# A change to a kernel

A Trainium2 kernel in raw Bass. Each change is traced through the code before it is run; then its result is given, and at the end why.

## The inputs

From the reference program:

~~~python
D_MODEL = 2048
BATCH = 1
SEQ = 256
DEPTH = 2
CHUNK = 64
Q_BLOCK = 128
N_A = DEPTH // 2
N_B = DEPTH - N_A
PLE_DIM = 256
RMS_EPS = 1e-6
NEG_INF = -1e30
SB_HEAD_DIM = 128
SB_HEADS = D_MODEL // SB_HEAD_DIM
SB_WIDTH = SB_HEADS * SB_HEAD_DIM
QK_NOPE_DIM = 128
QK_ROPE_DIM = 64
V_HEAD_DIM = 128
MLA_HEADS = D_MODEL // V_HEAD_DIM
Q_LORA_RANK = D_MODEL // 4
KV_LORA_RANK = D_MODEL // 4
MLA_WIDTH = MLA_HEADS * V_HEAD_DIM
QK_HEAD_DIM = QK_NOPE_DIM + QK_ROPE_DIM
ROPE_THETA = 10000.0
DEPTH_2 = 1
MIX_WIDTH = D_MODEL
ATTN_WIDTH = MIX_WIDTH // 2
CONV_WIDTH = MIX_WIDTH - ATTN_WIDTH
N_HEADS = 8
HEAD_DIM = ATTN_WIDTH // N_HEADS
QK_DIM = HEAD_DIM // 2
CONV_K = 3
D_FF = ((8 * D_MODEL + 3 * 256 - 1) // (3 * 256)) * 256
N_BUCKETS = 32
MAX_DISTANCE = 128
NORM_EPS = 1e-6
SUBLN_EPS = 1e-5
IN_COLS = 3 * ATTN_WIDTH + 3 * CONV_WIDTH
_drawn_inputs = setup_inputs
def setup_inputs(seed=0):
    out = dict(first_inputs(seed))
    for name, value in second_inputs(seed + 1).items():
        if name != "x":
            out[name + "_2"] = value
    return out
def setup_inputs(seed=0):
    import zlib
    import numpy as np
    out = dict(_drawn_inputs(seed))
    spreads = {}
    factors = {'lambda_q2_2': 8.0,
     'lambda_k2_2': 8.0,
     'subln_gain_2': 31.068,
     'conv_norm_gain_2': 22.538,
     'norm_ffn_post_2': 2.675,
     'lambda_q1_2': 64.0,
     'lambda_k1_2': 8.0}
    for name, (base, spread) in spreads.items():
        noise = np.random.default_rng([zlib.crc32(name.encode()), seed]).standard_normal(out[name].shape)
        drawn = base * np.exp(spread * noise) if base else spread * noise
        out[name] = __import__('jax').numpy.asarray(drawn.astype(out[name].dtype))
    for name, factor in factors.items():
        out[name] = (out[name] * factor).astype(out[name].dtype)
    return out
~~~

## The kernel

This version passes the check below. Parts that the changes do not touch are left out, as marked.

~~~python
import itertools
import math
from collections import deque
from contextlib import ExitStack
from dataclasses import dataclass, field
import numpy as np
import concourse.bass as bass
from concourse import mybir
F32 = mybir.dt.float32
F32R = mybir.dt.float32r
BF16 = mybir.dt.bfloat16
ALU = mybir.AluOpType
ACT = mybir.ActivationFunctionType
AX = mybir.AxisListType
P = 128
S = 256
D = 2048
KD = D // P
ROWS = [("pre0", 16), ("pre1", 16), ("mixpre", 16), ("post0", 16), ("post1", 16), ("kv", 16), ("mixpost", 16),
        ("ffnpre", 16), ("ffnpost", 16), ("ckv", 4), ("cq", 4), ("cw0", 8), ("cw1", 8), ("cw2", 8), ("cn", 8),
        ("sub", 1)]
GCOL = {n: sum(r for _, r in ROWS[:i]) for i, (n, r) in enumerate(ROWS)}
NROW2 = sum(r for _, r in ROWS) - P
NRAW = 3
NSPL = 4
AHEAD = 4
NEAR = 9
CH = 1024
CONST = ["ident", "tri", "ones", "perm", "mask", "cos", "sin", "negones"]
CW = {"cos": 256, "sin": 256}
NCST = sum(CW.get(n, P) for n in CONST)
OUTB = ((0, 4), (4, 4), (8, 4), (12, 2), (14, 2))
OUTB2 = ((0, 4), (4, 2), (6, 4), (10, 4), (14, 2))
RESB = ((0, 1), (1, 1)) + tuple((c, 2) for c in range(2, KD, 2))
YPARTS = ((0, 0, 1024), (0, 1024, 2048), (1, 0, 1024), (1, 1024, 1536), (1, 1536, 2048))
APART = (("mixpost", 7),)
XPARTS = ((0, 2), (2, 4), (4, 6), (6, 8), (8, 12), (12, 16))
QBLOCKS_B = ((0, slice(0, P)), (P, slice(P, 384)))
FIRST = (("x", 0), ("w", 0), ("x", 1), ("w", 1), ("w", 2), ("x", 2), ("x", 3))
QBLOCKS = ((0, P), (P, 384))
class Signals:
    def __init__(self):
        self.count, self.when, self.final = {}, {}, False
    def begin(self, final):
        self.count, self.final = {}, final
    def ev(self, sem, *names, by=1):
        n = self.count.get(sem, 0) + by
        self.count[sem] = n
        for name in names:
            self.when[name] = (sem, n)
        return sem, by
    def now(self, sem):
        return sem, self.count.get(sem, 0)
    def at(self, *name):
        return self.when[name] if self.final else None
class Waits:
    def __init__(self, e):
        self.e, self.seen = e, {}
    def wait_ge(self, *tokens):
        for token in tokens:
            if token is not None and self.seen.get(token[0], 0) < token[1]:
                self.seen[token[0]] = token[1]
                self.e.wait_ge(*token)
class Blank:
    def _none(self, *a, **kw):
        return self
# ... lines 67 to 102 left out
    def pairs(self):
        return (self.nt + 1) // 2
    def width(self, p):
        return min(2, self.nt - 2 * p)
class Plan:
    def __init__(self):
        self.steps, self.made = [], set()
        self.fg, self.bg = deque(), deque()
        self.groups, self.chunks = {}, []
        self.bank = {}
        self.ring = 0
        self.split = self.split_lo = 0
    def put(self, kind, *args, makes=()):
        self.steps.append((kind, *args))
        self.made.update(makes)
# ... lines 118 to 130 left out
    def drain(self, queue):
        while queue:
            self.turn(queue)
    def need(self, name):
        while name not in self.made:
            if not self.fg and not self.bg:
                raise ValueError(f"nothing makes {name}")
            self.turn(self.fg)
            if name not in self.made:
                self.turn(self.bg)
    def take(self, n):
        b = self.ring
        self.ring = (b + n) % 6
        return [(b + i) % 6 for i in range(n)]
    def splits(self, upto, lag=1):
        while self.split <= min(upto, self.total - 1):
            self.put("split_hi", self.split)
            self.split += 1
        while self.split_lo <= min(upto - lag, self.total - 1):
            self.put("split_lo", self.split_lo)
            self.split_lo += 1
    def begin(self, g, banks=None):
        nb = 2 if g.natural else (g.nt + 1) // 2 * (1 if g.one else 2)
        g.banks = banks or self.take(nb)
        g.bank_war = {b: self.bank.get(b) for b in g.banks}
        if g.name in self.groups:
            raise ValueError(f"two groups named {g.name}")
        self.groups[g.name] = g
    def feed(self, g):
        ci = g.fed
        ks = g.kts[ci:ci + (1 if ci < g.ones else g.per)]
        g.fed += len(ks)
        w = g.nt * P
        if g.view:
            parts = [p for j, k in enumerate(ks) for p in g.view(j, k)]
        else:
            parts = [(0, len(ks) * w, g.src[ks[0] * P:(ks[-1] + 1) * P, g.c0:g.c0 + w]
                      .rearrange("(c p) n -> p c n", p=P))]
        i = len(self.chunks)
        self.chunks.append((parts, len(ks) * w))
        g.chunks.append(i)
        if i < NEAR:
            self.splits(i + 1, 0)
        else:
            self.splits(i + min(AHEAD - 1, 2 + (i - NEAR) // 2))
        for k in ks:
            self.need((*g.x, k))
        self.put("chunk", i, g.name, ci, ks, 0)
        self.turn(self.bg)
        self.put("chunk", i, g.name, ci, ks, 1)
        self.turn(self.fg)
        self.turn(self.bg)
    def rest(self, g):
        while g.fed < len(g.kts):
            self.feed(g)
    def dense(self, g, banks=None):
        self.begin(g, banks)
        self.rest(g)
    def evict(self, g):
        kind = "nat" if g.natural else "tmp" if g.tmp else "evict"
        self.put(kind, g.name)
        for b in g.banks:
            self.bank[b] = ("free", g.name, 0 if g.natural else g.banks.index(b) // (1 if g.one else 2))
    def last_chunk(self):
        return ("used", len(self.chunks) - 1)
def build(nc, a, cst, onehot, gains, lams, out):
    ctx = ExitStack()
    with ctx:
        BASE = 16512
        pos = [BASE]
        def at_(name, shape, dt, off):
            return nc.alloc_sbuf_tensor_at(name, shape, dt, offset=off)
        def sb(name, shape, dt=F32):
            n = int(np.prod(shape[1:])) * (2 if dt == BF16 else 4)
            t = at_(name, shape, dt, pos[0])
            pos[0] += (n + 31) // 32 * 32
            return t
        xT = sb("xT", [P, KD, S])
        H = sb("H", [P, KD, 2 * S], F32R)
        R1 = pos[0]
        O = at_("O", [P, KD, 2 * S], F32R, R1)
        SL = [R1 + 32768 + 18432 * s for s in range(2)]
# ... lines 213 to 217 left out
        T = at_("T", [P, KD, S], F32, SL[0])
        PP = at_("PP", [P, KD, S], F32, SL[1])
        RAWL = {"ckv": at_("RAWL0", [P, 4, S], F32, SL[1]), "cq": at_("RAWL1", [P, 4, S], F32, SL[0])}
        GC = at_("GC", [P, 4, S], F32, SL[0] + 12288)
        CT = [at_(f"CT{m}", [P, 4, S], F32, SL[1 - m] + 12288 * (1 - m)) for m in range(2)]
        XNAT = at_("XNAT", [P, 2, D], F32, BASE + 16384)
        GROW = at_("GROW", [P, D], F32, BASE + 32768)
        ACTS = at_("ACTS", [P, 24, 2 * S], F32R, R1)
        T2 = at_("T2", [P, 2, D], F32, R1 + 49152)
        SG = at_("SG", [P, 4, S], F32, R1 + 65536)
        XN = at_("XN", [P, 2, D], F32, SL[0])
        GN = at_("GN", [P, 2, P], F32, SL[1])
        OH = at_("OH", [32, 384], F32, SL[1] + 1024)
        RB = at_("RB", [32, 8], F32, SL[1] + 2560)
        MR = at_("MR", [1, 384], F32, SL[1] + 2592)
        BV = at_("BV", [8, 384], F32, SL[1] + 4128)
        LM = at_("LM", [1, 4, 64], F32, SL[1] + 5664)
        LP = at_("LP", [1, 2, 64], F32, SL[1] + 6688)
        LS = at_("LS", [1, 8], F32, SL[1] + 7200)
        NG = at_("NG", [P, 2, P], F32, SL[1] + 7232)
        pos[0] = R1 + 69632
        L1 = pos[0]
        CKV = sb("CKV", [P, 4, 2 * S], F32R)
        CQ = sb("CQ", [P, 4, 2 * S], F32R)
        RT = at_("RT", [P, 8, S], F32, L1)
        KRAW = at_("KRAW", [P, KD, 64], F32, L1 + 12288)
        KR = sb("KR", [P, S])
        PN = sb("PN", [P, 2, S])
        RAW = sb("RAW", [P, NRAW, CH])
        WH = sb("WH", [P, NSPL, CH], F32R)
        WL = sb("WL", [P, NSPL, CH], F32R)
        CS = sb("CS", [P, NCST])
# ... lines 250 to 255 left out
        GAIN = sb("GAIN", [P, 256])
        NLAM = sb("NLAM", [P, 3])
        EPS = sb("EPS", [P, 1])
        TMP = [sb(f"TMP{i}", [P, 2, S]) for i in range(2)]
        SQ = sb("SQ", [P, 2, S])
        ACC = sb("ACC", [P, 2, S])
        RSX = sb("RSX", [P, S])
        RS = sb("RS", [P, S])
        RC = sb("RC", [P, 2])
# ... lines 265 to 268 left out
        SUMS = sb("SUMS", [P, 2, P], F32R)
        RV, RW = SQ[:, 0, :], SQ[:, 1, :]
        SM = sb("SM", [P, 16])
        TMPG = [sb(f"TMPG{i}", [P, 2, S]) for i in range(2)]
        if pos[0] > 229344:
            raise ValueError(f"SBUF over by {pos[0] - 229344}")
        ps = ctx.enter_context(nc.psum_tensor("ps", [P, 8, 512], F32))
        bvd = nc.dram_tensor("bvd", (8, 384), F32, kind="Internal").ap()
        def sem(name):
            return ctx.enter_context(nc.semaphore(name))
        dense_done, turned, summed_sq, attended = sem("dense_done"), sem("turned"), sem("summed_sq"), sem("attended")
        hi_ready, copied, x_high, squared, act_att = (sem(n) for n in ("hi_ready", "copied", "x_high", "squared",
                                                                      "act_att"))
# ... lines 282 to 289 left out
        ev, at, now = sig.ev, sig.at, sig.now
        def gain(name, c, n=1):
            return GAIN[:, GCOL[name] + c:GCOL[name] + c + n]
        def bc(ap, n=2):
            return ap.unsqueeze(1).broadcast_to([P, n, ap.shape[-1]])
        def backwards(ap):
            dims = [list(d) for d in ap.ap]
            step, n = dims[-1]
            return bass.AP(ap.tensor, ap.offset + step * (n - 1), dims[:-1] + [[-step, n]])
        def twice(ap):
            return ap.rearrange("p (a b c) -> p a b c", a=8, b=2)
        def shared(i):
            k0 = 8 * groups["kr"].chunks.index(i)
            return KRAW[:, k0:k0 + 8, :].unsqueeze(2).broadcast_to([P, 8, 2, 64])
        def halves(ap):
            return ap.rearrange("p (b n) -> p b n", b=2)
        def goal(g, p):
            if g.tmp:
                return TMPG[g.tmp0 + p][:, :, :]
            dst = g.dst[:, 2 * p:2 * p + g.width(p), :]
            return backwards(dst) if g.back else dst
        def blocks_of(norm):
            return OUTB2 if norm == "mixpost" else OUTB
        def apart_block(norm):
            i = LASTSQ[norm]
            return next(f"out2_{n_}" for n_, (t0, _) in enumerate(blocks_of(norm)) if t0 == 2 * i)
        def tiles(t, c):
            return t[:, c:c + 2, :]
        LASTSQ = {"pre0": 7, "post0": 7, "kv": 7, "ckv": 1, "cq": 1, "post1": 7, "mixpre": 7, "conv": 3,
                  "mixpost": 7, "ffnpre": 7}
        NDIM = {"ckv": 512, "cq": 512, "conv": 1024}
        def xbank(c):
            return 7 if c == 1 else 4 + c // 2 % 2
        def ordered(total):
            pl = Plan()
            pl.total = total
            K16 = list(range(KD))
            def task(*units):
                return deque(u if isinstance(u, tuple) else (None, u) for u in units)
            def do(kind, *args, makes=(), frees=(), bank=()):
                def unit():
                    pl.put(kind, *args, *[pl.bank.get(b) for b in bank], makes=makes)
                    for b, name in frees:
                        pl.bank[b] = name
                return unit
            def both(*units):
                def unit():
                    for u in units:
                        u()
                return unit
            def xfetch(c):
                b = xbank(c)
                return do("xfetch", c, bank=sorted({b, xbank(c + 1)}),
                          frees=[(xbank(c + j), ("xcopy", c + j)) for j in range(2)])
            def xgain(c, n=2):
                return do("xgain", c, n, makes=[("h0", c + j) for j in range(n)])
            def square(norm, i):
                return do("square", norm, i, makes=[("sq", norm, i)])
            def addsq(norm, i):
                return do("addsq", norm, i)
            def rstd(norm, cols=False, b=6):
                units = [do("ones", norm, b, bank=[b], frees=[(b, ("rs", norm))]), do("rstd", norm, b,
                                                                                      makes=[("rs", norm)])]
                return units
            def rcols(norm):
                return do("rcols", norm, bank=[7], frees=[(7, ("rc", norm))], makes=[("rc", norm)])
# ... lines 356 to 378 left out
            def att_a(p):
                h0 = 2 * p
                pause = [None] if p == 7 else [None, None]
                return task(
                    do("a_scores", p, bank=[6, 7]), do("a_exp", p), None, do("a_soft", p), do("a_split", p), None, None,
                    do("a_cum", p), *pause,
                    do("a_pv", p, makes=[("pv", "A", p)]),
                    (("g", "A", p // 2), do("gated", "A", p, frees=[(6, ("ogate", "A", p)), (7, ("ogate", "A", p))])),
                    do("gated_low", "A", p, makes=[("o0", h0), ("o0", h0 + 1)]))
            w = a["w_in_a"][0]
            h = ("h0",)
            def head(name, c0, dst, war, **kw):
                g = Group(name, w, c0, 4, K16, H, h, dst=dst, war=war, **kw)
                pl.dense(g)
                if g.natural:
                    pl.need(("rc", "pre0"))
                pl.evict(g)
# ... lines 396 to 416 left out
            def outproj(name, src, kts, xs, x, dst, norm):
                gs = [Group(f"{name}{n_}", src, P * t0, nt, kts, xs, x, per=8 // nt, dst=dst[:, t0:t0 + nt, :],
                            lead=n_ == 1, solo=(norm, t0 // 2) in APART) for n_, (t0, nt) in enumerate(blocks_of(norm))]
                for n_, (t0, nt) in enumerate(blocks_of(norm)):
# ... lines 421 to 439 left out
                    for i in range(t0 // 2, (t0 + nt) // 2):
# ... lines 441 to 443 left out
                        if (norm, i) not in APART:
                            pl.put("tgain", norm, i)
            def residual(norm, war, made):
                units = []
                for n_, (c, n) in enumerate(RESB):
                    u = [do("res", norm, c, n, war)]
                    if n_:
                        c0, n0 = RESB[n_ - 1]
                        u.append(do("res_low", norm, c0, n0, makes=[(*made, c0 + q) for q in range(n0)]))
                    units.append(both(*u))
                units.append(do("res_low", norm, KD - 2, 2, makes=[(*made, KD - 2), (*made, KD - 1)]))
                return units
# ... lines 456 to 460 left out
                def pp(m, banks=None):
                    g = Group(f"pp{l}_{m}", wpp, 512 * m, 4, [0, 1], CQ, ("ptile", l), dst=PP[:, 4 * m:4 * m + 4, :],
                              war=(("pv", "AB"[l], 7),), one=True)
                    pl.dense(g, banks)
                    return g
# ... lines 466 to 481 left out
                def gated(m):
                    if m:
                        pl.evict(gates[m])
                    pl.put("sigm", l, m)
                    made = [[(nextnorm, 4 * m + 2 * n_ + q) for q in range(2)] for n_ in range(2)]
                    war = pl.o_read if l else pl.h_read
                    pl.fg.append(task(do("gupd", l, m), do("next", l, m, 0, war, makes=made[0]),
                                      do("next", l, m, 1, war, makes=[*made[1], ("next", l, m, 1)])))
# ... lines 490 to 506 left out
            wait_next = (("next", 0, 3, 1), None)
            pl.bg.append(task(wait_next, None, both(*rstd("kv")), None, None, None, rcols("kv")))
            pl.fg.append(task(*[do("hb", c, pl.xs_read, makes=[("hb", c), ("hb", c + 1)]) for c in range(0, KD, 2)]))
            def latent(name, src, xs, x, war):
# ... lines 511 to 536 left out
            def att_b(p):
                h0 = 2 * p
                j = p // 2
                return task(
                    (("rope", j), do("b_scores", p, bank=[6, 7])), do("b_soft", p), None, do("b_prob", p), None,
                    do("b_turn", p), None, do("b_pv", p, makes=[("pv", "B", p)]),
                    (("g", "B", j), do("gated", "B", p, pl.hkv_read,
                                       frees=[(6, ("ogate", "B", p)), (7, ("ogate", "B", p))])),
                    do("gated_low", "B", p, makes=[("o1", h0), ("o1", h0 + 1)]))
# ... lines 546 to 551 left out
                def groupb(name, src, xs, x, dst, kts=K4, **kw):
                    g = Group(f"{name}b{j}", src, kw.pop("c0", 512 * j), kw.pop("nt", 4), kts, xs, x, dst=dst, **kw)
                    pl.dense(g)
                    pl.evict(g)
                def group_g():
                    groupb("g", a["w_in_b"][0], O, ("hb",), gT[s], kts=K16, c0=512 + 512 * j, norm="kv", silu=True,
                           war=war)
                    pl.made.add(("g", "B", j))
# ... lines 560 to 565 left out
                def vq(jj, k, j=j):
                    return [(jj * 512, 512, w_uq[k * P:(k + 1) * P, 4 * j:4 * j + 4, 0:128])]
                def vr(jj, k, j=j):
                    return [(jj * 256, 256, w_uq[k * P:(k + 1) * P, 4 * j:4 * j + 4, 128:192])]
# ... lines 570 to 584 left out
            def att_c(hd):
                return task(
                    do("c_scores", hd, bank=[6, 7]), do("c_bias", hd), do("c_soft", hd), None, do("c_prob", hd), None, None, None,
                    do("c_turn", hd), None,
                    do("c_pv", hd, makes=[("pv", "C", hd)], frees=[(6, ("ccopy", hd))]),
                    None, do("c_ones", hd), do("c_rstd", hd, frees=[(7, ("cvar", hd))]),
                    do("c_norm", hd, pl.xs_read), do("c_low", hd, makes=[("o2", hd)]))
            def block2(name, c0, **kw):
                g = Group(name, w, c0, 4, K16, H, h, norm="mixpre", **kw)
                pl.dense(g)
                pl.need(("rs", "mixpre"))
                return g
# ... lines 597 to 607 left out
                g = block2(f"hc{m}", 5120 + 512 * m, tmp=True,
                           war=(("conv", 0),) if m else (("gupd", 1, 3),))
                if m:
                    pl.need(("conv", 0, 1))
                pl.evict(g)
                pl.put("cmul", m)
                if m:
                    pl.need(("o2", 3))
                pl.fg.append(task(do("cfir", m, 0, 0), do("cfir", m, 0, 1), both(do("cfir", m, 0, 2), do("cfir", m, 1, 0)),
                                  do("cfir", m, 1, 1), do("cfir", m, 1, 2, makes=[("cfir", m, 1)])))
                g = block2(f"hb{m}", 3072 + 512 * m, tmp=True, war=(("cmul", m),))
                pl.need(("cfir", m, 1))
                pl.evict(g)
                if m == 0:
                    pl.fg.append(task(do("conv", m, 0), do("conv", m, 1, makes=[("conv", 0, 1)])))
            pl.h2_read = pl.last_chunk()
            pl.fg.append(task(do("conv", 1, 0), do("conv", 1, 1, makes=[("conv", 1, 1)]), both(*rstd("conv", b=7)),
                              *[both(*([do("cnorm", c, pl.xs_read)] if c < 8 else []),
                                     *([do("cnorm_low", c - 2, makes=[("o2", 6 + c), ("o2", 7 + c)])] if c else []))
                                for c in range(0, 10, 2)]))
            outproj("out2_", a["w_out_2"][0], K16, O, ("o2",), T, "mixpost")
            pl.drain(pl.bg)
            both(*rstd("mixpost"))()
            pl.put("tgain", "mixpost", 7)
            units = residual("mixpost", pl.h2_read, ("h3",))
            both(*units[0:3])()
            pl.fg.append(task(*units[3:]))
            wg, wu, wdn = a["w_gate_2"][0], a["w_up_2"][0], a["w_down_2"][0]
            acts_war = pl.last_chunk()
            def up(f, f0):
                tiles_ = ("a24",) if f0 else ("a", 0)
                ups = [do("up", f, n_, f - f0, acts_war) for n_ in range(2)]
                low = [do("up_low", f, n_, f - f0, makes=[(*tiles_, 4 * f + 2 * n_ + q) for q in range(2)]
                          + ([("up", f, 1)] if n_ else [])) for n_ in range(2)]
                pl.fg.append(task(ups[0], both(ups[1], low[0]), low[1]))
            g0 = Group("fg0", wg, 0, 4, K16, H, ("h3",), dst=SG, slow=True, late=True)
            u0 = [Group(f"fu0{'ab'[n_]}", wu, 2 * P * n_, 2, K16, H, ("h3",), per=4, tmp=True, tmp0=n_, late=True,
                        war=(("conv", 1),)) for n_ in range(2)]
            pl.begin(g0)
            pl.begin(u0[0])
            pl.bg.append(task((("h3", KD - 1), None),
                              *[both(square("ffnpre", i), *([addsq("ffnpre", i)] if i else [])) for i in range(8)], None, both(*rstd("ffnpre"))))
            for n_ in range(4):
                pl.feed(g0)
                pl.feed(g0)
                if n_ == 3:
                    pl.evict(g0)
                pl.feed(u0[0])
            pl.evict(u0[0])
            pl.dense(u0[1])
            pl.evict(u0[1])
            pl.need(("rs", "ffnpre"))
            pl.put("late_scale", "fg0", "ffnpre", True)
            for g in u0:
                pl.put("late_scale", g.name, "ffnpre", False)
            up(0, 0)
            prev = ("up", 0)
            for part, (f0, f1) in enumerate(((0, 6), (6, 11))):
                for f in range(max(f0, 1), f1):
                    g = Group(f"fg{f}", wg, 512 * f, 4, K16, H, ("h3",), dst=SG, norm="ffnpre", silu=True,
                              war=(("up", f - 1),), lead=f in (1, 6))
                    pl.dense(g)
                    pl.need(("up", f - 1, 1))
                    pl.evict(g)
                    g = Group(f"fu{f}", wu, 512 * f, 4, K16, H, ("h3",), tmp=True, norm="ffnpre",
                              war=(("up", f - 1),))
                    pl.dense(g)
                    pl.evict(g)
                    up(f, f0)
                if part == 0:
                    for m in range(4):
                        g = Group(f"dn0_{m}", wdn, 512 * m, 4, list(range(24)), ACTS, ("a", 0), natural=True,
                                  dst=T2[:, :, 512 * m:512 * m + 512])
                        pl.dense(g, [6, 7] if m == 3 else None)
                        if m < 3:
                            pl.evict(g)
                    acts_war = pl.last_chunk()
            pl.h3_read = pl.groups["fu10"].chunks[-1]
            for m in range(4):
                g = Group(f"dn1_{m}", wdn, 512 * m, 4, list(range(24, 44)), ACTS, ("a24",), natural=True, k0=24,
                          halves=m == 3, onto=m == 3)
                pl.begin(g, [6, 7] if m == 3 else None)
                if m == 0:
                    b0 = (pl.ring + 2) % 6
                    units = [None] * 3
                    for q in range(4):
                        units += [None, do("rows", q, b0, bank=[b0, b0 + 1]), None,
                                  do("rows_out", q, b0, frees=[(b, ("rowed", q)) for b in (b0, b0 + 1)])]
                    pl.bg.append(task(*units))
                pl.rest(g)
                pl.put("down", m)
                for b in g.banks:
# ... lines 700 to 707 left out
        INRSX = ("pre0", "kv", "mixpre", "ffnpre")
        loads = [i for i, (parts, _) in enumerate(chunks) if parts]
        place = {i: n for n, i in enumerate(loads)}
        XHIGH = {"post0": O, "post1": O, "mixpost": H}
        def normed(norm):
            return RSX if norm in INRSX else RS
# ... lines 714 to 725 left out
                return tiles(RAWL[norm], 2 * i), ("ready", norm, i)
# ... lines 727 to 729 left out
        def slot_of(kind, p):
            return (p // 2) % 2, 2 * (p % 2)
        def rope_tiles(which):
            return [KR[:, :]] if which == "kr" else [qR[which % 2][:, i, :] for i in range(2)]
        def tensor_engine(e):
            pe = Waits(e)
            def mm(o, l, r, start=False):
                return e.matmul(o, l, r, start=start, stop=True, skip_group_check=True)
            def idle(n, when):
                l, r = (TMPG[1][:, 0, 0:P], TMPG[1][:, 1, 0:P]) if when == "first" else (C["ones"], C["cos"][:, 0:P])
                for _ in range(n):
                    mm(ps[:, 6 if when == "first" else 7, S:384], l, r, True)
            def tr(o, i):
                idn = C["ident"] if i.shape[0] == P else C["ident"][0:i.shape[0], 0:i.shape[0]]
                return e.transpose(o, i, idn)
# ... lines 745 to 802 left out
            def pv(kind, slot, vi, nb, p):
                for j in range(nb):
                    vc = (vi + j) * P
                    mm(ps[:, 6 + j, P:S], Vn[slot][:, 1, vc:vc + P], F1[:, j, S:384], True)
                    m = mm(ps[:, 6 + j, 0:S], Vn[slot][:, 0, vc:vc + P], F1[:, j, 0:S])
                m.then_inc(*ev(attended, ("pv", kind, p)))
            def turn(j):
                tr(ps[:, 6 + j, 0:P], F2[:, j, 0:P])
                tr(ps[:, 6 + j, P:S], F2[:, j, P:S])
                return tr(ps[:, 6 + j, S:384], F2[:, j, S:384])
            for kind, *args in steps:
# ... lines 814 to 838 left out
                elif kind == "ones":
# ... lines 840 to 842 left out
                    if not apart:
                        pe.wait_ge(at(*war) if war else None, at("in", "cst"), at("acc", norm, i))
                        pe.wait_ge(at("folded", norm))
                        mm(ps[:, b, 0:S], C["ones"], ACC[:, 0, :], True).then_inc(*ev(summed_sq, ("ones", norm)))
                    else:
                        pe.wait_ge(at("sqhalf", norm))
# ... lines 849 to 852 left out
                elif kind == "rcols":
                    norm, war = args
                    pe.wait_ge(at(*war) if war else None, at("rs", norm))
                    rs = normed(norm)
                    tr(ps[:, 7, 0:P], rs[:, 0:P])
                    tr(ps[:, 7, P:S], rs[:, P:S]).then_inc(*ev(turned, ("trc", norm)))
                elif kind == "gain1":
                    pe.wait_ge(at(*args[0]), at("in", "gain1"))
# ... lines 861 to 865 left out
                elif kind == "lam_all":
                    pe.wait_ge(at(*args[0]), at("lamv",))
                    mm(ps[:, 7, 0:3], C["ones"][0:1, :], LS[:, 4:7], True).then_inc(*ev(turned, ("tlam",)))
                elif kind == "ptiles":
                    l, war = args[0], args[-1]
# ... lines 871 to 875 left out
                elif kind == "a_scores":
                    p, w6, w7 = args
                    s, i0 = slot_of("A", p)
                    pe.wait_ge(at(*w6), at(*w7), at("ready", f"q{p // 2}", p % 2), at("ready", f"k{p // 2}", p % 2))
                    for j in range(2):
                        q, k = qT[s][:, i0 + j, :], kT[s][:, i0 + j, :]
# ... lines 882 to 896 left out
                elif kind == "a_pv":
                    p, = args
                    s, i0 = slot_of("A", p)
                    pe.wait_ge(at("weights", "A", p), at("ready", f"v{p // 2}", 0))
                    pv("A", s, i0, 2, p)
                elif kind == "b_scores":
                    p, w6, w7 = args
                    s, i0 = slot_of("B", p)
                    jg = p // 2
                    pe.wait_ge(at(*w6), at(*w7), at("ready", f"kb{jg}", p % 2), at("ready", f"qb{jg}", p % 2),
                               at("roped", "kr"), at("roped", jg))
                    for b in (6, 7):
# ... lines 909 to 925 left out
                elif kind == "b_pv":
                    p, = args
                    s, i0 = slot_of("B", p)
                    pe.wait_ge(at("weights", "B", p), at("ready", f"vb{p // 2}", 0))
                    pv("B", s, i0, 2, p)
                elif kind == "c_scores":
                    hd, w6, w7 = args
                    s, i = hd // 4, hd % 4
                    pe.wait_ge(at(*w6), at(*w7), at("ready", f"qc{s}", i // 2), at("ready", f"kc{s}", i // 2))
                    for q0, o in QBLOCKS_B:
                        for j in range(2):
# ... lines 937 to 944 left out
                elif kind == "c_pv":
                    hd, = args
                    pe.wait_ge(at("weights", "C", hd), at("ready", f"vc{hd // 4}", 0))
                    pv("C", hd // 4, hd % 4, 1, hd)
                elif kind == "c_ones":
                    hd, = args
                    pe.wait_ge(at("csq", hd))
                    mm(ps[:, 7, 0:S], C["ones"], F2[:, 0, 0:S], True).then_inc(*ev(attended, ("cones", hd)))
                elif kind == "rope_perm":
                    which, war = args
                    pe.wait_ge(at(*war), at("krs",) if which == "kr" else at("ready", f"rb{which}", 0))
                    for n_, x in enumerate(rope_tiles(which)):
                        m = mm(ps[:, 7, n_ * S:(n_ + 1) * S], C["perm"], x, n_ == 0)
                    m.then_inc(*ev(turned, ("perm", which)))
                elif kind == "rows":
                    m_, b0, *wars = args
                    pe.wait_ge(*[at(*war) for war in wars], at("xres", "mixpost", KD - 2))
                    for t in range(2):
                        for j in range(4):
                            m = tr(ps[:, b0 + t, j * P:(j + 1) * P], xT[:, 4 * m_ + j, t * P:(t + 1) * P])
                    m.then_inc(*ev(turned, ("trow", m_)))
        def scalar_engine(e):
            ac = Waits(e)
            table = [0]
            def act(o, i, f, **kw):
                need = 1 if f in (ACT.Exp, ACT.Ln) else 2 if f in (ACT.Silu, ACT.Sigmoid) else table[0]
                if need == 1 and table[0] != 1:
                    e.preload_act_table_set("natural_log_exp_and_others")
                table[0] = need
                return e.activation(o, i, f, **kw)
            def exp_table():
                if table[0] != 1:
                    e.preload_act_table_set("natural_log_exp_and_others")
                    table[0] = 1
            sq_free, acc_free = [None], [None]
            def softmax_exp(b0, n, scale, p, kind):
                for j in range(n):
                    for q, (c0, c1) in enumerate(QBLOCKS):
                        cc = 2 * q + j
                        m = e.activation(F2[:, j, c0:c1], ps[:, b0 + j, c0:c1], ACT.Exp, bias=SM[:, 4 + cc:5 + cc],
                                         scale=scale, accum_out=SM[:, 8 + cc:9 + cc])
                m.then_inc(*ev(act_att, ("exps", kind, p)))
            for kind, *args in steps:
# ... lines 988 to 994 left out
                elif kind in ("evict", "tmp"):
# ... lines 996 to 998 left out
                    for p in range(g.pairs):
# ... lines 1000 to 1002 left out
                        for name in g.war:
                            ac.wait_ge(at(*name, g.tmp0 + p) if g.tmp else at(*name))
                        if g.one:
                            act(dst, ps[:, b, :].rearrange("p (a b) -> p a b", a=2), ACT.Copy).then_inc(
# ... lines 1007 to 1093 left out
                elif kind == "gated":
                    which, p = args[0], args[1]
                    OB = {"A": O, "B": H}[which]
# ... lines 1097 to 1228 left out
        def scalar_loads(e):
            e.dma_start(GN[:, 0, :], gains[0:P, :]).then_inc(*ev(landed["gain0"], ("in", "gain0"), by=16))
        def vector_engine(e):
            dv = Waits(e)
            def tt(o, x, y, op):
                return e.tensor_tensor(o, x, y, op)
            def stt(o, x, s, y, op0, op1):
                return e.scalar_tensor_tensor(out=o, in0=x, scalar=s, in1=y, op0=op0, op1=op1)
            def ts(o, x, s1, op0, s2=None, op1=None):
                if op1 is None:
                    return e.tensor_scalar(o, x, s1, None, op0)
                return e.tensor_scalar(o, x, s1, s2, op0, op1)
            def newton(o, v, w, done):
                stt(w, o, -0.5, o, ALU.mult, ALU.mult).then_inc(*ev(small))
                dv.wait_ge(now(small))
                tt(w, w, v, ALU.mult).then_inc(*ev(small))
                dv.wait_ge(now(small))
                stt(o, w, 1.5, o, ALU.add, ALU.mult).then_inc(*ev(small, done))
            def low_of(dst, c, name, n, *events):
                for j in range(n):
                    m = stt(dst[:, c + j, S:2 * S], xT[:, c + j, :], gain(name, c + j),
                            dst[:, c + j, 0:S].bitcast(F32), ALU.mult, ALU.subtract)
                m.then_inc(*ev(x_low, *events))
            def sum_squares(norm, i):
                tt(ACC[:, :, :], ACC[:, :, :], SQ[:, :, :], ALU.add).then_inc(*ev(added, ("acc", norm, i)))
                if i == LASTSQ[norm] and (norm, i) not in APART:
                    dv.wait_ge(now(added))
                    tt(ACC[:, 0, :], ACC[:, 0, :], ACC[:, 1, :], ALU.add).then_inc(*ev(added, ("folded", norm)))
            def softmax_max(b0, n, scale, p, kind):
                dv.wait_ge(now(dve_att))
                e.tensor_reduce(SM[:, 0:n], ps[:, b0:b0 + n, 0:P], AX.X, ALU.max)
                e.tensor_reduce(SM[:, 2:2 + n], ps[:, b0:b0 + n, P:384], AX.X, ALU.max).then_inc(*ev(dve_att))
                dv.wait_ge(now(dve_att))
                ts(SM[:, 4:8], SM[:, 0:4], -scale, ALU.mult).then_inc(*ev(dve_att, ("negmax", kind, p)))
            def softmax_sum(p, kind):
                dv.wait_ge(at("exps", kind, p))
                e.reciprocal(SM[:, 12:16], SM[:, 8:12]).then_inc(*ev(dve_att))
                dv.wait_ge(now(dve_att))
            e.memset(TMPG[1][:, :, :], 0.0).then_inc(*ev(small, ("zeros",)))
            e.memset(EPS[:, :], 1e-6).then_inc(*ev(small, ("eps",)))
            for kind, *args in steps:
# ... lines 1270 to 1279 left out
                elif kind in ("evict", "tmp"):
# ... lines 1281 to 1284 left out
                    for p in range(g.pairs):
# ... lines 1286 to 1291 left out
                        dv.wait_ge(at("half", g.name, p))
                        tt(dst, ps[:, b:b + n, 0:S], dst, ALU.add).then_inc(*ev(evicted, *names))
                    if g.norm:
                        dv.wait_ge(at("rs", g.norm))
                        for p, dst in enumerate(dsts):
                            dv.wait_ge(at("sum", g.name, p))
# ... lines 1298 to 1301 left out
                elif kind == "late_scale":
                    g, norm, silu = groups[args[0]], args[1], args[2]
                    dv.wait_ge(at("rs", norm))
                    for p in range(g.pairs):
                        dst = TMPG[g.tmp0 + p][:, :, :] if g.tmp else g.dst[:, 2 * p:2 * p + 2, :]
# ... lines 1307 to 1325 left out
                elif kind == "rstd":
                    norm, b = args
                    rs = normed(norm)
                    dv.wait_ge(at("ln", norm))
                    ts(RV, ps[:, b, 0:S], 1.0 / NDIM.get(norm, D), ALU.mult, 1e-6, ALU.add).then_inc(
                        *ev(small, ("var", norm)))
                    dv.wait_ge(at("rs0", norm), at("var", norm))
# ... lines 1333 to 1352 left out
                elif kind == "lam_dot":
                    dv.wait_ge(at("in", "lm"))
                    tt(LP[:, :, :], LM[:, 0:4:2, :], LM[:, 1:4:2, :], ALU.mult).then_inc(*ev(small))
                    dv.wait_ge(now(small))
                    e.tensor_reduce(LS[:, 0:2], LP[:, :, :], AX.X, ALU.add).then_inc(*ev(small, ("lamdot",)))
                    dv.wait_ge(at("lamexp",))
                    tt(LS[:, 4:5], LS[:, 3:4], LS[:, 2:3], ALU.subtract).then_inc(*ev(small))
                    dv.wait_ge(now(small))
                    ts(LS[:, 4:5], LS[:, 4:5], -(0.8 - 0.6 * math.exp(0.0)), ALU.add).then_inc(*ev(small))
                    dv.wait_ge(now(small))
                    stt(LS[:, 7:8], LS[:, 4:5], -1.0, LS[:, 4:5], ALU.mult, ALU.max).then_inc(*ev(small))
# ... lines 1364 to 1381 left out
                elif kind == "a_soft":
                    p, = args
                    dv.wait_ge(at("softplus", p), at("cum", p - 1) if p else None)
                    stt(F2[:, :, :], ps[:, 6:8, 0:384], 0.0, F1[:, :, :], ALU.max, ALU.add).then_inc(*ev(dve_att))
                    dv.wait_ge(now(dve_att))
                    tt(F2[:, :, 0:P], F2[:, :, 0:P], bc(C["mask"]), ALU.mult)
# ... lines 1388 to 1394 left out
                elif kind == "gated":
# ... lines 1396 to 1399 left out
                    name = "o0" if which == "A" else "o1"
                    dv.wait_ge(at("pv", which, p), at("ready", gname, p % 2),
                               at(name, 2 * p - 4) if p >= 2 else now(x_low))
                    tt(tm[:, :, :], ps[:, 6:8, 0:S], gT[s][:, i0:i0 + 2, :], ALU.mult).then_inc(
                        *ev(dve_att, ("ogate", which, p)))
                elif kind == "gated_low":
                    which, p = args
                    OB = {"A": O, "B": H}[which]
# ... lines 1408 to 1424 left out
                elif kind == "c_bias":
                    hd, = args
                    dv.wait_ge(at("scores", "C", hd), at("in", "rt"))
                    tt(ps[:, 6:8, 0:P], ps[:, 6:8, 0:P], bc(RT[:, hd, P:S]), ALU.add)
                    tt(ps[:, 6:8, P:384], ps[:, 6:8, P:384], bc(RT[:, hd, :]), ALU.add).then_inc(*ev(dve_att))
                elif kind == "c_soft":
                    hd, = args
# ... lines 1432 to 1447 left out
                elif kind == "c_rstd":
                    hd = args[0]
                    vv = F1[:, 0, 0:S]
                    dv.wait_ge(at("cones", hd))
                    ts(vv, ps[:, 7, 0:S], 1.0 / P, ALU.mult, NLAM[:, 2:3], ALU.add).then_inc(
                        *ev(dve_att, ("cvar", hd)))
                    dv.wait_ge(now(dve_att))
# ... lines 1455 to 1468 left out
                elif kind == "res":
                    norm, c, n, _ = args
                    tm = TMP[c // 2 % 2][:, c % 2:c % 2 + n, :]
                    dv.wait_ge(at("rs", norm), at("tgain", norm, c // 2),
                               at("xres", norm, c - 4 if c > 4 else 1) if c >= 4 else now(x_low))
                    tt(tm, T[:, c:c + n, :], bc(RS[:, :], n), ALU.mult).then_inc(*ev(x_low))
                    dv.wait_ge(now(x_low))
                    tt(xT[:, c:c + n, :], xT[:, c:c + n, :], tm, ALU.add).then_inc(*ev(x_low, ("xres", norm, c)))
                elif kind == "res_low":
                    norm, c, n = args
# ... lines 1479 to 1486 left out
                elif kind == "gupd":
                    l, m_ = args
                    for n_ in range(2):
                        c = 4 * m_ + 2 * n_
                        dv.wait_ge(at("sigm", l, m_, n_), at("ready", f"pp{l}_{m_}", n_))
                        tt(tiles(T, c), tiles(T, c), tiles(PP, c), ALU.mult).then_inc(*ev(added))
                    dv.wait_ge(now(added))
                    for n_ in range(2):
                        c = 4 * m_ + 2 * n_
                        tt(tiles(xT, c), tiles(xT, c), tiles(T, c), ALU.add).then_inc(
                            *ev(added, ("xnew", l, c), ("gupd", l, m_, n_)))
                elif kind == "next":
# ... lines 1499 to 1511 left out
                elif kind == "lat_norm":
                    name, c = args
                    tm = TMP[c // 2]
                    dv.wait_ge(at("rs", name), now(x_low))
                    for j in range(2):
                        m = stt(tm[:, j, :], RAWL[name][:, c + j, :], gain(name, c + j), RS[:, :], ALU.mult, ALU.mult)
# ... lines 1518 to 1525 left out
                elif kind == "kr_scale":
                    dv.wait_ge(at("rs", "kv"), at("sum", "kr", 0))
                    tt(KR[:, :], KR[:, :], RSX[:, :], ALU.mult).then_inc(*ev(evicted, ("krs",)))
                elif kind == "rope":
# ... lines 1530 to 1543 left out
                elif kind == "cmul":
                    m_, = args
                    for n_ in range(2):
                        gtile = tiles(GC, 2 * n_)
                        dv.wait_ge(at("ready", f"hc{m_}", n_), at("ready", f"gc{m_}", n_))
                        tt(gtile, gtile, TMPG[n_][:, :, :], ALU.mult).then_inc(*ev(added, ("cmul", m_, n_)))
                elif kind == "cfir":
# ... lines 1551 to 1553 left out
                        dv.wait_ge(at("cmul", m_, n_), at("pv", "C", 3) if m_ else None)
                        for u, y, ch in uy:
                            m = ts(y, u, gain("cw2", ch), ALU.mult)
                    else:
                        dv.wait_ge(at("tap", m_, n_, tap - 1))
                        for u, y, ch in uy:
                            m = stt(y[:, tap:S], u[:, 0:S - tap], gain(f"cw{2 - tap}", ch), y[:, tap:S],
                                    ALU.mult, ALU.add)
                    m.then_inc(*ev(added, ("tap", m_, n_, tap)))
                elif kind == "conv":
                    m_, n_ = args
                    i = 2 * m_ + n_
                    c2 = tiles(CT[m_], 2 * n_)
                    dv.wait_ge(at("ready", f"hb{m_}", n_), at("tap", m_, n_, 2))
                    tt(c2, c2, TMPG[n_][:, :, :], ALU.mult).then_inc(*ev(added, ("cmix", m_, n_), ("conv", m_, n_)))
                    if i:
                        dv.wait_ge(at("sq", "conv", i), at("acc", "conv", i - 1))
                        sum_squares("conv", i)
                elif kind == "cnorm":
                    c, war = args
                    tm = TMP[c // 2 % 2]
                    dv.wait_ge(at("rs", "conv"), now(x_low))
                    for j in range(2):
                        m = stt(tm[:, j, :], CT[c // 4][:, c % 4 + j, :], gain("cn", c + j), RS[:, :],
                                ALU.mult, ALU.mult)
                    m.then_inc(*ev(x_low, ("cn", c)))
                elif kind == "cnorm_low":
                    c, = args
                    tm = TMP[c // 2 % 2]
                    dv.wait_ge(at("xhi", "cn", c), at("cn", c))
                    tt(O[:, 8 + c:10 + c, S:2 * S], tm[:, :, :], O[:, 8 + c:10 + c, 0:S].bitcast(F32),
                       ALU.subtract).then_inc(*ev(x_low, ("o2", 8 + c), ("o2", 9 + c)))
                elif kind == "up":
                    f, n_, fk, war = args
                    k = 4 * fk + 2 * n_
                    tm = TMPG[n_]
                    dv.wait_ge(at("ready", f"fu{f}", n_) if f else at("ready", f"fu0{'ab'[n_]}", 0),
                               at("ready", f"fg{f}", n_))
                    tt(tm[:, :, :], tm[:, :, :], tiles(SG, 2 * n_), ALU.mult).then_inc(*ev(added, ("upmul", f, n_)))
                elif kind == "up_low":
                    f, n_, fk = args
                    k = 4 * fk + 2 * n_
                    tm = TMPG[n_]
                    dv.wait_ge(at("xhi", "up", f, n_), at("upmul", f, n_))
                    base = 0 if f < 6 else 24
                    tt(ACTS[:, k:k + 2, S:2 * S], tm[:, :, :], ACTS[:, k:k + 2, 0:S].bitcast(F32),
                       ALU.subtract).then_inc(*ev(x_low, ("up", f, n_), *([("up", f)] if n_ else []),
                                                  *[("a24" if base else "a", *(() if base else (0,)), base + k + q)
                                                    for q in range(2)]))
                elif kind == "down":
                    m_, = args
                    g = groups[f"dn1_{m_}"]
                    cols = slice(512 * m_, 512 * m_ + 512)
                    dv.wait_ge(at("in", "grow"))
                    if g.onto:
                        dv.wait_ge(at("dsq", m_, 0))
                        tt(T2[:, 0, cols], ps[:, g.banks[0], :], GROW[:, cols], ALU.mult).then_inc(
                            *ev(added, ("dgain", m_, 0)))
                        continue
                    dv.wait_ge(at("full", g.name, 0), at("ready", f"dn0_{m_}", 0))
                    for t in range(2):
                        tt(T2[:, t, cols], ps[:, g.banks[t], :], T2[:, t, cols], ALU.add).then_inc(
                            *ev(evicted, ("dsum", m_, t), *([("free", g.name, 0)] if t else [])))
                    for t in range(2):
                        dv.wait_ge(at("dsq", m_, t), at("dsum", m_, t))
                        tt(T2[:, t, cols], T2[:, t, cols], GROW[:, cols], ALU.mult).then_inc(
                            *ev(added, ("dgain", m_, t)))
                elif kind == "last_norm":
                    dv.wait_ge(at("dsq", 3, 1))
                    e.tensor_reduce(SM[:, 8:10], SM[:, 0:8].rearrange("p (t m) -> p t m", t=2), AX.X, ALU.add).then_inc(
                        *ev(small, ("rowsum",)))
                    dv.wait_ge(now(small))
                    ts(SM[:, 10:12], SM[:, 8:10], 1.0 / D, ALU.mult, 1e-6, ALU.add).then_inc(*ev(small))
                    tt(T2[:, 1, 1536:D], ps[:, 7, :], GROW[:, 1536:D], ALU.mult).then_inc(*ev(added, ("dgain", 3, 1)))
                    dv.wait_ge(at("rs0", "ffnpost"), now(small))
                    newton(RC[:, :], SM[:, 10:12], SM[:, 14:16], ("rs", "ffnpost"))
                elif kind == "finish":
                    dv.wait_ge(at("rs", "ffnpost"), at("rowed", 3), at("dgain", 3, 1))
                    for n_, (t_, c0, c1) in enumerate(YPARTS):
                        d = T2[:, t_, c0:c1]
                        stt(d, d, RC[:, t_:t_ + 1], XNAT[:, t_, c0:c1], ALU.mult, ALU.add).then_inc(
                            *ev(added, ("y", n_)))
        def sync_engine(e):
            sp = Waits(e)
            xr = a["x"].rearrange("a (t p) d -> p (a t) d", p=P)
            def load_chunk(i):
                slot = place[i] % NRAW
                if place[i] >= NRAW:
                    sp.wait_ge(at("lo", loads[place[i] - NRAW]))
                for off, n, src in chunks[i][0]:
                    dst = RAW[:, slot, off:off + n]
                    if len(src.shape) == 3:
                        dst = dst.rearrange("p (a b) -> p a b", a=src.shape[1])
                    e.dma_start(dst, src).then_inc(*ev(raw_in[slot], ("raw", i), by=16))
            e.dma_start(CS[:, 0:P], cst[:, 0:P]).then_inc(*ev(landed["ident"], ("in", "ident"), by=16))
            def load_x(m):
                c0, c1 = XPARTS[m]
                e.dma_start(XN[:, :, P * c0:P * c1], xr[:, :, P * c0:P * c1]).then_inc(
                    *ev(landed[f"x{m}"], ("in", f"x{m}"), by=16))
# ... lines 1653 to 1706 left out
        def _(e):
            tensor_engine(e)
        @block.vector
        def _(e):
            vector_engine(e)
        @block.scalar
        def _(e):
            scalar_loads(e)
            scalar_engine(e)
        @block.gpsimd
        def _(e):
            gpsimd_engine(e)
        @block.sync
        def _(e):
            sync_engine(e)
_INS = ["x", "p", "w_in_a", "w_out_a", "w_in_b", "w_uq", "w_out_b", "w_dkv", "w_uk", "w_uv", "w_ple_proj",
# ... lines 1723 to 1752 left out
def kernel(**inputs):
# ... lines 1754 to 1757 left out
    for name in _INS:
        v = np.ascontiguousarray(inputs[name])
        arrays[f"in_{name}"] = v
        aps[name] = nc.dram_tensor(f"in_{name}", v.shape, mybir.dt.from_np(v.dtype), kind="ExternalInput").ap()
    cst, oh = constants()
    arrays["cst"], arrays["oh"] = cst, oh
    c_ap = nc.dram_tensor("cst", cst.shape, F32, kind="ExternalInput").ap()
    o_ap = nc.dram_tensor("oh", oh.shape, F32, kind="ExternalInput").ap()
# ... lines 1766 to 1771 left out
    g_ap = nc.dram_tensor("gains", arrays["gains"].shape, F32, kind="ExternalInput").ap()
    l_ap = nc.dram_tensor("lams", arrays["lams"].shape, F32, kind="ExternalInput").ap()
    y = nc.dram_tensor("out", (1, S, D), F32, kind="ExternalOutput").ap()
# ... lines 1775 to 1778 left out
~~~

## The check

Each version is built for the chip and then run in the instruction-level simulator with its race detector on. The run must end, and the outputs must be finite and agree with the reference within bounds. A version can fail by a data race, a semaphore race, a deadlock, NaN or inf, wrong values, a read of memory that it has not written, or a refusal by the build. The simulator fills memory that was never written with NaN and refuses most reads of bytes that still belong to an earlier tile. The race detector takes semaphore waits and drains, with what follows from them, as order. Queue order serves between TensorE's matmuls and transposes, except in the row-tile case below; on another engine it does not order a compute instruction's write after an earlier compute instruction's read, whatever the distance. It also counts as data races, when nothing orders them, two engines on one PSUM bank and 32-partition quadrant, reads included; two matmuls from different row tiles of one tiling mode into one bank and quadrant; and two Pool instructions in which different Q7 cores both read or both write the same 16 partitions, the cores being counted from each operand's start partition. A wait on an engine's compute instruction covers its earlier compute instructions. Most reads of SBUF or PSUM bytes last written under another tensor's name are refused, padding included.

## Change 1, to the kernel above

~~~diff
--- before.py
+++ after.py
@@ -641,26 +641,19 @@
                           + ([("up", f, 1)] if n_ else [])) for n_ in range(2)]
                 pl.fg.append(task(ups[0], both(ups[1], low[0]), low[1]))
             g0 = Group("fg0", wg, 0, 4, K16, H, ("h3",), dst=SG, slow=True, late=True)
-            u0 = [Group(f"fu0{'ab'[n_]}", wu, 2 * P * n_, 2, K16, H, ("h3",), per=4, tmp=True, tmp0=n_, late=True,
-                        war=(("conv", 1),)) for n_ in range(2)]
+            u0 = Group("fu0", wu, 0, 4, K16, H, ("h3",), slow=True, tmp=True, late=True, war=(("conv", 1),))
             pl.begin(g0)
-            pl.begin(u0[0])
-            pl.bg.append(task((("h3", KD - 1), None),
-                              *[both(square("ffnpre", i), *([addsq("ffnpre", i)] if i else [])) for i in range(8)], None, both(*rstd("ffnpre"))))
-            for n_ in range(4):
+            pl.begin(u0, [*pl.take(2), 6, 7])
+            squares = [both(square("ffnpre", i), *([addsq("ffnpre", i)] if i else [])) for i in range(8)]
+            scaled = [do("late_scale", "fg0", "ffnpre", True), do("late_scale", "fu0", "ffnpre", False)]
+            pl.bg.append(task((("h3", KD - 1), None), *[u for q in squares for u in (q, None)], *rstd("ffnpre"),
+                              *scaled, lambda: up(0, 0)))
+            for n_ in range(8):
                 pl.feed(g0)
-                pl.feed(g0)
-                if n_ == 3:
+                if n_ == 7:
                     pl.evict(g0)
-                pl.feed(u0[0])
-            pl.evict(u0[0])
-            pl.dense(u0[1])
-            pl.evict(u0[1])
-            pl.need(("rs", "ffnpre"))
-            pl.put("late_scale", "fg0", "ffnpre", True)
-            for g in u0:
-                pl.put("late_scale", g.name, "ffnpre", False)
-            up(0, 0)
+                pl.feed(u0)
+            pl.evict(u0)
             prev = ("up", 0)
             for part, (f0, f1) in enumerate(((0, 6), (6, 11))):
                 for f in range(max(f0, 1), f1):
@@ -1587,8 +1580,7 @@
                     f, n_, fk, war = args
                     k = 4 * fk + 2 * n_
                     tm = TMPG[n_]
-                    dv.wait_ge(at("ready", f"fu{f}", n_) if f else at("ready", f"fu0{'ab'[n_]}", 0),
-                               at("ready", f"fg{f}", n_))
+                    dv.wait_ge(at("ready", f"fu{f}", n_), at("ready", f"fg{f}", n_))
                     tt(tm[:, :, :], tm[:, :, :], tiles(SG, 2 * n_), ALU.mult).then_inc(*ev(added, ("upmul", f, n_)))
                 elif kind == "up_low":
                     f, n_, fk = args
~~~

### Trace

1. The diff, in order.
 - Hunk 1a: `fu0a` and `fu0b` (2 tiles, `per=4`) become one group `fu0` (4 tiles, `slow=True, tmp=True, late=True`), writing TMPG[0] and TMPG[1].
 - Hunk 1b: the group opens on `[*pl.take(2), 6, 7]`, so PSUM banks 6 and 7 join it; the ring advances 2 less than before.
 - Hunk 1c: the background task now has a `None` after each square, then `*rstd("ffnpre")` as two units, then both `late_scale` units and `up(0, 0)`.
 - Hunk 1d: the feeds are 8 of `fg0` alternating with 8 of `fu0`; `need(("rs","ffnpre"))` and the foreground `late_scale` puts go.
 - Hunk 2: `up` waits on `("ready","fu0",n_)` instead of `fu0a`/`fu0b`.

2. Shapes and banks. `begin` wants `(4+1)//2*2 = 4` banks for `fu0`, and the list has 4. The eviction adds `ps[:, b:b+n, 0:S]`, one bank per tile, two banks per pair. `evict` frees bank b for pair `index(b)//2`, so pair 1 (TMPG[1]) owns banks 6 and 7. Ring positions stay even, so `take(2)` gives an adjacent pair. The shape question closes.

3. TMPG hazard. For a tmp group the war wait is `at(*name, g.tmp0 + p)`, which gives `("conv",1,0)` and `("conv",1,1)`. Both are posted by `conv` with `m_ = 1`. `up` reads `("ready","fu0",0)` and `("ready","fu0",1)`. Later groups use the same form of name (`f"fu{f}"`, n_), so the naming matches. The exact eviction lines are partly left out.

4. Do the 8 feeds finish each group? A tile row is 4*128 = 512 columns and CH is 1024, so a chunk carries 2 k-tiles. The old code fed `fg0` eight times before its eviction, which agrees with 16 k-tiles. `fu0` has the same shape and finishes at n_ = 7.

5. The ring moves by 4+2 = 6 positions, i.e. 0 mod 6, where it moved 8 before. Later `b0 = (pl.ring + 2) % 6` is relative to the ring, so the row banks keep their place relative to the `dn1` groups. This closes.

6. When does `h3` finish? `RESB` has 2+7 = 9 entries, so `residual` returns 10 units. Three are run at once: they make `("h3",0)` and `("h3",1)`. Seven go to the foreground: unit 3 makes h3 2 and 3, and unit 9 makes 14 and 15. One `turn(self.fg)` runs per feed.
 - Feed 1 (`fg0` chunk 0) needs h3 0 and 1, already made.
 - Feed 3 (`fg0` chunk 1) needs h3 2 and 3, made in feed 1.
 - Feed 7 (`fg0` chunk 3) needs 6 and 7, made in feed 3, and its foreground turn runs unit 9.
 No `need` has to add turns. The printed conv task ended with o2 14 and 15, which outproj needed, so it leaves nothing ahead in the foreground. The outproj lines left out could add work, and are not guessed at.

7. Where does `ones` for `ffnpre` fall? A feed does `chunk ... 0`, `turn(bg)`, `chunk ... 1`, `turn(fg)`, `turn(bg)`. The body of `turn` is left out; taking its printed use, one unit per turn:
 - The background queue was drained before this task.
 - In feed 7 the last background turn passes the gate `(("h3", KD-1), None)`.
 - Feeds 8 to 16 give 9*2 = 18 turns.
 - Turns 1 to 16 run square 0, None, ..., square 7, None. A middle one, square 4, is turn 9, in feed 12.
 - Turn 17 is the first turn of feed 16: `ones`.
 - Turn 18 is the second turn of feed 16: `rstd`.
 Feed 16 is `fu0` at n_ = 7, its last chunk. So `ones` is put between `chunk(..., 0)` and `chunk(..., 1)` of that chunk, before `pl.evict(u0)`.

8. Which bank does it use? `rstd(norm, cols=False, b=6)` is called with its default, so `ones` does `mm(ps[:, b, 0:S], C["ones"], ACC[:, 0, :], True)` on bank 6. Bank 6 holds tile 2 of the open group. Is there a wait that keeps the two apart? The unit takes `pl.bank.get(6)` when it is put. The `("free","fu0",1)` entry is written only by `evict`, which comes later, so the wait is the older `("rs","mixpost")`. Nothing holds `ones` behind the group.

9. Effect on the values. By the Trainium skill's page on PSUM, a matmul with `first_mm` clears the bits of the whole 2 KiB bank over the quadrants it writes and overwrites its own columns. Columns 0:256 of tile 2 lose seven and a half chunks of sums. The remaining half adds onto the sum of squares there, and overwrites wherever the bits are clear. The eviction then carries this to TMPG[1], into `up` and the output. The values are wrong.

10. Effect on ordering. `ones` increments `summed_sq` and the rstd step reads bank 6: VectorE does `ts(RV, ps[:, b, 0:S], ...)` after its `ln` wait, and the `ln` event comes from ScalarE code left out. TensorE meanwhile goes on to half 1 of the last chunk. A matmul there into bank 6 would have to wait for `("rs","ffnpre")` or `("var","ffnpre")`; the group's `bank_war` was fixed at `begin` with the older user, so it cannot name either. The `chunk` lines are partly left out, but pair 1 still has contributions due in the last chunk whether the halves divide k-tiles, operand parts or pairs in order. The same PSUM page says a TensorE write with another engine's read on one bank and quadrant collides, even at disjoint columns, and that a semaphore must guard the bank. These accesses are unordered.

11. Could a small miscount rescue it? One turn later puts `ones` after half 1 but still before `evict`, so tile 2 is still lost. Two or more turns later it would follow the eviction and take `("free","fu0",1)`, which is the safe order. An earlier gate only worsens it. The remaining room lies in the unseen `turn` and outproj lines.

12. The moved scaling. `late_scale` and `up(0, 0)` run in the feeds of `fg1`, after the `fu0` eviction. `need(("up", 0, 1))` before the `fg1` eviction keeps SG intact, and `late_scale` waits on `("rs", norm)`. This closes.

13. Weighing. The riskiest place is bank 6: an open accumulation group with a `start=True` matmul inside it. The unguarded reads of bank 6 beside the remaining matmuls are met as the statistics are read, before the damaged values can reach the output comparison. Forecast: a data race on PSUM bank 6, with wrong values behind it.

Verdict before the run: it fails with a data race (chance of passing: 12 in 100).

### Result

The version failed with a data race.

~~~text
PsumBankConflict: PSUM bank conflict (core 0): Activation READ(ps) and the earlier PE WRITE(ps) both use PSUM bank 6, partitions 0-31, and nothing orders them: the earlier instruction is PE instruction #8166 and engine Activation is only synchronized with PE instructions through #8162.
Prior Instruction I-9154 :  PE Matmult out=[dt.float32@ps_set+3328:[[4096, 128], [1, 256]]] in=[dt.float32r@H_50_set+7680:[[8192, 128], [1, 256]], dt.float32r@WL_92_set+2816:[[4096, 128], [1, 128]]] start_tensor_calc=False stop_tensor_calc=True tile_size=(128, 128) tile_position=(0, 0) 
Current Instruction I-19104 : ACT Activation wait:S[summed_sq]>=10 out=[dt.float32@SQ_102_set+256:[[512, 128], [1, 256]]] in=[dt.float32@ps_set+3072:[[4096, 128], [1, 256]], dt.float32@EPS_99_set:[[1, 128], [1, 1]], 0.00048828125, 0] func=ActivationFunctionType.Ln  update:S[squared]++1
~~~

## Trying a fix

Steps 8 and 10 found it. The Activation READ is the `Ln` of `rstd` at `ps+3072`, bank 6; the PE WRITE at `ps+3328`, same bank, is `fu0`'s tile 2, k-tile 15. Its #8166 exceeds the covered #8162. The statistics must follow `pl.evict(u0)`.

~~~diff
--- before.py
+++ after.py
@@ -647,5 +647,6 @@
             squares = [both(square("ffnpre", i), *([addsq("ffnpre", i)] if i else [])) for i in range(8)]
             scaled = [do("late_scale", "fg0", "ffnpre", True), do("late_scale", "fu0", "ffnpre", False)]
-            pl.bg.append(task((("h3", KD - 1), None), *[u for q in squares for u in (q, None)], *rstd("ffnpre"),
+            pl.bg.append(task((("h3", KD - 1), None), *[u for q in squares for u in (q, None)],
+                              (("evicted", "fu0"), None), *rstd("ffnpre"),
                               *scaled, lambda: up(0, 0)))
             for n_ in range(8):
@@ -655,4 +656,5 @@
                 pl.feed(u0)
             pl.evict(u0)
+            pl.made.add(("evicted", "fu0"))
             prev = ("up", 0)
             for part, (f0, f1) in enumerate(((0, 6), (6, 11))):
~~~

The gate opens only after `pl.evict(u0)`, so `ones` takes `("free", "fu0", 1)` and follows the group's last read of bank 6. Five units then fall in the first three feeds of `fg1`, and `need(("up", 0, 1))` still precedes its eviction. The gate is likely a plain hold in the left-out `turn`, as with `wait_next`. Remaining risk: a second fault in the left-out eviction or `late_scale` lines. A pass is more likely than not. Chance of passing: 77 in 100.

The patched version passed the check.

The run confirms that gating the statistics behind the eviction ends the race; the patched version was not run on a chip. It cures the fault and gives up only issuing the statistics inside the last `fu0` feed. "must follow `pl.evict(u0)`" holds only for a bank of `fu0`, as bank 6 is: through `b`, a bank of `fg0`, evicted one feed earlier, could serve too. That `turn` holds a gate, and that `("free", "fu0", 1)` is posted after the group's last read of bank 6, rest on left-out lines; the pass fits both.

## Why change 1 failed

The rule, two engines on one PSUM bank and quadrant without order, is the check's and the Trainium skill's PSUM page's. In the kernel before, `fu0a` and `fu0b` drew from the ring of banks 0 to 5, so bank 6 was free for the statistics. A chip is harmed too: such an overlap raises `PSUM_COLLISION`, and the `start=True` matmul clears the open group's bits, losing sums with no error.

The trace in hindsight. The forecast of a data race on bank 6 was right. Steps 7, 8 and 10 decided it: `ones` in the last feed, bank 6 still open, and later matmuls unordered with the readers. The count "seven and a half chunks" in step 9 depends on how the left-out `chunk` lines divide a chunk into halves, so it is not established. The message shows a matmul into columns 256:512, whose bits `ones` cleared without setting them again; the first write there after `ones` overwrites, so those columns lose their earlier sums as well. Step 7 rested on a guess at `turn`, and step 10 on unseen `chunk` and Ln lines; the result settles that the reported reader is the Ln. The wrong values of step 9 are a second fault, not run alone; the patched version lacks it, since `ones` follows the eviction.

To carry over. When an accumulation group is moved onto a PSUM bank that other work also uses, check whether that work can be issued between the group's `begin` and the eviction that records the bank's free event; if it can, no recorded wait keeps the two apart.
